# A change to a kernel

A Trainium2 kernel in Tile. Each change is traced through the code before it is run; then its result is given, and at the end why.

## The inputs

From the reference program:

~~~python
D_MODEL = 2048
BATCH = 1
SEQ = 256
DEPTH = 1
HEAD_DIM = 128
MIX_WIDTH = D_MODEL
A_HEADS = MIX_WIDTH // (2 * HEAD_DIM)
B_HEADS = MIX_WIDTH // (2 * HEAD_DIM)
A_WIDTH = A_HEADS * HEAD_DIM
B_WIDTH = B_HEADS * HEAD_DIM
DIFF_DIM = HEAD_DIM // 2
IN_WIDTH = 3 * A_WIDTH + 3 * B_WIDTH
DILATED_CONFIGS = ((128, 1), (512, 4), (2048, 16))
ROPE_THETA = 500000.0
ROPE_FRACTION = 4
D_FF = ((-(-8 * D_MODEL // 3) + 255) // 256) * 256
Q_BLOCK = 128
RMS_EPS = 1e-6
SUBLN_EPS = 1e-5
NEG_INF = -1e30
FOX_HEADS = 8
FOX_HD = 128
FOX_WIDTH = FOX_HEADS * FOX_HD
MLSTM_HEADS = 4
MLSTM_DQK = 128
MLSTM_DV = 256
MLSTM_QK_WIDTH = MLSTM_HEADS * MLSTM_DQK
MLSTM_V_WIDTH = MLSTM_HEADS * MLSTM_DV
MLSTM_CHUNK = 64
D_FF_2 = 5632
CONV_W = 3
EPS = 1e-6
OFF_FQ = 0
OFF_FK = OFF_FQ + FOX_WIDTH
OFF_FV = OFF_FK + FOX_WIDTH
OFF_FF = OFF_FV + FOX_WIDTH
OFF_MQ = OFF_FF + FOX_HEADS
OFF_MK = OFF_MQ + MLSTM_QK_WIDTH
OFF_MV = OFF_MK + MLSTM_QK_WIDTH
OFF_MO = OFF_MV + MLSTM_V_WIDTH
def setup_inputs(seed=0):
    out = dict(first_inputs(seed))
    for name, value in second_inputs(seed + 1).items():
        if name != "x":
            out[name + "_2"] = value
    return out
def setup_inputs(seed=0):
    import zlib
    import numpy as np
    out = dict(_drawn_inputs(seed))
    spreads = {}
    factors = {'lambda_qk': 8.0,
     'subln': 3.917,
     'norm_ffn': 3.302,
     'q_norm_g_2': 4.08,
     'k_norm_g_2': 3.201,
     'm_i_bias_2': 64.0,
     'conv_b_2': 4.135}
    for name, (base, spread) in spreads.items():
        noise = np.random.default_rng([zlib.crc32(name.encode()), seed]).standard_normal(out[name].shape)
        drawn = base * np.exp(spread * noise) if base else spread * noise
        out[name] = __import__('jax').numpy.asarray(drawn.astype(out[name].dtype))
    for name, factor in factors.items():
        out[name] = (out[name] * factor).astype(out[name].dtype)
    return out
~~~

## The kernel

This version passes the check below.

~~~python
import math
from contextlib import ExitStack
import numpy as np
import concourse.bass as bass
import concourse.tile as tile
from concourse import mybir
from concourse._compat import with_exitstack
F32 = mybir.dt.float32
F32R = mybir.dt.float32r
AF = mybir.ActivationFunctionType
ALU = mybir.AluOpType
AX = mybir.AxisListType
PSUM = bass.MemoryType.PSUM
P = 128
S = 256
D = 2048
KC = D // P
FF = 5632
FC = FF // P
HD = 128
EPS = 1e-6
SUBLN_EPS = 1e-5
LAM_INIT = 0.8 - 0.6 * math.exp(-0.3 * 0)
NEG = -1e30
WARM = 8
PARTS = ((0, 4), (4, 8), (8, 11))
N_SUM = 0
N_SUMD = 0
TT_BUFS = 1
N_SUMW = 0
G_ATTN, G_FFN, G_FINAL, G_N1, G_N2 = 0, 16, 32, 48, 64
G_MN, G_SUB, G_Q, G_K = 80, 88, 89, 90
G_CW = 91
G_CB = G_CW + 3 * 2 * FC
G_LQ = G_CB + 2 * FC
G_BIAS = G_LQ + 256
G_TOT = G_BIAS + 16
C_ID = 0
C_TRI = 128
C_CM = 384
C_CMT = 640
C_TOT = 896
R_MASK = 0
R_CA, R_SA, R_CB, R_SB = 512, 768, 1024, 1280
R_TOT = 1536
@with_exitstack
def body(ctx: ExitStack, tc: tile.TileContext, xT, xn, gfr, gp, cst, rst, w1, wo1, wgu, wd,
         wgate, wmo, wmv, wmq, wmk, wfox, wgs, wpr, wo2, wup, wd2, out):
    nc = tc.nc
    pe, act, dve, pool = nc.tensor, nc.scalar, nc.vector, nc.gpsimd
    cp = ctx.enter_context(tc.tile_pool(name="cp", bufs=1))
    xp = ctx.enter_context(tc.tile_pool(name="xp", bufs=8))
    rp = ctx.enter_context(tc.tile_pool(name="rp", bufs=3))
    sp = ctx.enter_context(tc.tile_pool(name="sp", bufs=4))
    np_ = ctx.enter_context(tc.tile_pool(name="np", bufs=1))
    psp = ctx.enter_context(tc.tile_pool(name="psp", bufs=8, space=PSUM))
    def raw_tile(src):
        t = rp.tile([P, 2048], F32, tag="raw", name="raw")
        n = src.shape[-1]
        nc.sync.dma_start(t[:, :n], src)
        return t
    def wtiles():
        wh = sp.tile([P, 1024], F32R, tag="wh", name="wh")
        wl = sp.tile([P, 1024], F32R, tag="wl", name="wl")
        return wh, wl
    def split(src, n):
        wh, wl = wtiles()
        act.copy(wh[:, :n], src)
        dve.tensor_sub(wl[:, :n], src, wh[:, :n].bitcast(F32))
        return wh, wl
    def bank(name="d"):
        t = psp.tile([P, 512], F32, tag="d", name=name)
        return t
    class Pair:
        def __init__(self, tag, pool_=xp):
            self.t = pool_.tile([P, 2, 2, S], F32R, tag=tag, name=tag)
            self.s = None
        def hi(self, j):
            return self.t[:, 0, j, :]
        def lo(self, j):
            return self.t[:, 1, j, :]
        def a(self, p, j, t):
            return self.t[:, p, j, t * P:(t + 1) * P]
        def put(self, j, src, scale=None):
            h, l = self.hi(j), self.lo(j)
            if scale is None:
                act.copy(h, src)
                dve.tensor_sub(l, src, h.bitcast(F32))
            else:
                act.activation(h, src, AF.Copy, scale=scale)
                dve.scalar_tensor_tensor(l, src, scale, h.bitcast(F32), op0=ALU.mult, op1=ALU.subtract)
        def put2(self, src):
            h, l = self.t[:, 0], self.t[:, 1]
            act.copy(h, src)
            dve.tensor_sub(l, src, h.bitcast(F32))
        def sums(self, stag, v):
            f = sx.tile([P, 4, P], F32, tag="sf", name="sf", bufs=2)
            a11, a12, a21, a22 = v[:, 0, 0:P], v[:, 1, 0:P], v[:, 0, P:S], v[:, 1, P:S]
            pool.tensor_sub(f[:, 0], a21, a22)
            pool.tensor_sub(f[:, 2], a11, a21)
            pool.tensor_sub(f[:, 1], f[:, 0], a11)
            pool.tensor_add(f[:, 3], a12, f[:, 1])
            s = sx.tile([P, 2, 4, P], F32R, tag=stag, name=stag)
            act.copy(s[:, 0], f)
            dve.tensor_sub(s[:, 1], f, s[:, 0].bitcast(F32))
            self.s = s
    def mm3(ps, ah, al, wh, wl, start, stop):
        pe.matmul(ps, ah, wh, start=start, stop=False)
        pe.matmul(ps, ah, wl, start=False, stop=False)
        pe.matmul(ps, al, wh, start=False, stop=stop)
    def mm_w(ps, wh, wl, pr, j, start, stop):
        pe.matmul(ps, wh, pr.t[:, :, j, :], start=start, stop=False)
        pe.matmul(ps[:, 0:S], wl, pr.hi(j), start=False, stop=stop)
    def wstat(ps, src, xs, first=True, last=True):
        raw = raw_tile(src)
        n = 2 * len(xs)
        h = (n + 1) // 2
        for a, b in ((0, h), (h, n)):
            wh, wl = split(raw[:, a * P:b * P], (b - a) * P)
            for k in range(a, b):
                o = (k - a) * P
                mm_w(ps, wh[:, o:o + P], wl[:, o:o + P], xs[k // 2], k % 2,
                     first and k == 0, last and k == n - 1)
    def xstat(src4, xr, pre=(), then=None):
        pp = (bank(), bank())
        for q in range(4):
            raw = pre[q] if q < len(pre) else raw_tile(src4[q])
            if then and q in then:
                then[q]()
            for h, kn in ((0, 1), (1, 1), (2, 2)) if pre and q == 0 else ((0, 2), (2, 2)):
                wh, wl = split(raw[:, h * 512:(h + kn) * 512], kn * 512)
                for kk in range(kn):
                    k = q * 4 + h + kk
                    a, b = wh[:, kk * 512:(kk + 1) * 512], wl[:, kk * 512:(kk + 1) * 512]
                    pr, j = xr[k // 2], k % 2
                    for t in range(2):
                        mm3(pp[t], pr.a(0, j, t), pr.a(1, j, t), a, b, k == 0, k == KC - 1)
        return pp
    def gemm(srcs, xs, n_sum):
        nk = len(xs)
        c = [[bank(), bank()], [bank(), bank()]]
        n_plain = nk - n_sum
        for i in range(n_plain):
            raw = raw_tile(srcs[i])
            for j in range(2):
                wh, wl = split(raw[:, j * 1024:(j + 1) * 1024], 1024)
                for t in range(2):
                    for n in range(2):
                        o = n * 512
                        mm3(c[t][n], xs[i].a(0, j, t), xs[i].a(1, j, t), wh[:, o:o + 512], wl[:, o:o + 512],
                            i == 0 and j == 0,
                            i == n_plain - 1 and j == 1 and (n_sum == 0 or (t == 1 and n == 1)))
        if n_sum == 0:
            return c, None
        p1, p5, p6, p7 = bank(), bank(), bank(), bank()
        p2, p3, p4 = c[0][0], c[0][1], c[1][0]
        for i in range(n_plain, nk):
            st, sp_ = i == n_plain, i == nk - 1
            raw = raw_tile(srcs[i])
            b11, b12, b21, b22 = (raw[:, o:o + 512] for o in (0, 512, 1024, 1536))
            tt = sx.tile([P, 4, 512], F32, tag="tt", name="tt", bufs=TT_BUFS)
            b1122 = raw.rearrange("p (a b) -> p a b", b=512)[:, 0:4:3, :]
            dve.tensor_add(tt[:, 0:2], b1122, b12.unsqueeze(1).to_broadcast([P, 2, 512]))
            dve.tensor_add(tt[:, 2], tt[:, 0], b22)
            dve.tensor_add(tt[:, 3], tt[:, 2], b21)
            pr = xs[i]
            s = pr.s
            def S_(q):
                return s[:, 0, q], s[:, 1, q]
            def A_(j, t):
                return pr.a(0, j, t), pr.a(1, j, t)
            wh, wl = split(b11, 512)
            mm3(p1, *A_(0, 0), wh[:, 0:512], wl[:, 0:512], st, sp_)
            wh, wl = split(raw[:, 1024:2048], 1024)
            mm3(p2, *A_(1, 0), wh[:, 0:512], wl[:, 0:512], n_plain == 0 and st, sp_)
            mm3(p3, *S_(3), wh[:, 512:1024], wl[:, 512:1024], n_plain == 0 and st, sp_)
            wh, wl = split(tt[:, 0:2].rearrange("p a b -> p (a b)"), 1024)
            mm3(p5, *S_(0), wh[:, 0:512], wl[:, 0:512], st, sp_)
            mm3(p7, *S_(2), wh[:, 512:1024], wl[:, 512:1024], st, sp_)
            wh, wl = split(tt[:, 2:4].rearrange("p a b -> p (a b)"), 1024)
            mm3(p6, *S_(1), wh[:, 0:512], wl[:, 0:512], st, sp_)
            mm3(p4, *A_(1, 1), wh[:, 512:1024], wl[:, 512:1024], n_plain == 0 and st, sp_)
        return c, (p1, p5, p6, p7)
    ET_BUFS = 10
    def et(name):
        t = sx.tile([P, 512], F32, tag="et", name=name, bufs=ET_BUFS)
        return t
    def parts(c, p):
        p1, p5, p6, p7 = p
        s1, x22, u2, u3, u4 = et("s1"), et("x22"), et("u2"), et("u3"), et("u4")
        act.copy(x22, c[1][1])
        act.copy(s1, p1)
        dve.tensor_add(u2, p6, s1)
        dve.tensor_add(u3, p7, u2)
        dve.tensor_sub(u4, u2, p5)
        return s1, x22, u2, u3, u4
    def blocks(c, p):
        if p is None:
            return c
        s1, x22, u2, u3, u4 = parts(c, p)
        o = [[et("c11"), et("c12")], [et("c21"), et("c22")]]
        dve.tensor_add(o[0][0], c[0][0], s1)
        dve.tensor_sub(o[0][1], c[0][1], u4)
        dve.tensor_add(o[1][0], c[1][0], u3)
        dve.tensor_sub(x22, x22, u3)
        dve.tensor_add(o[1][1], p[1], x22)
        return o
    def add_blocks(c, p, g):
        def r(t, n):
            o = g * 1024 + n * 512
            return resid[:, t, o:o + 512]
        if p is None:
            for t in range(2):
                for n in range(2):
                    dve.tensor_add(r(t, n), c[t][n], r(t, n))
            return
        s1, x22, u2, u3, u4 = et("s1"), None, et("u2"), et("u3"), et("u4")
        dve.tensor_add(r(1, 1), c[1][1], r(1, 1))
        act.copy(s1, p[0])
        pool.tensor_add(r(0, 0), r(0, 0), s1)
        dve.tensor_add(u2, p[2], s1)
        dve.tensor_add(u3, p[3], u2)
        dve.tensor_sub(u4, u2, p[1])
        pool.tensor_sub(r(0, 1), r(0, 1), u4)
        pool.tensor_add(r(1, 0), r(1, 0), u3)
        pool.tensor_sub(r(1, 1), r(1, 1), u3)
        dve.tensor_add(r(0, 0), c[0][0], r(0, 0))
        dve.tensor_add(r(0, 1), c[0][1], r(0, 1))
        dve.tensor_add(r(1, 0), c[1][0], r(1, 0))
        dve.tensor_add(r(1, 1), p[1], r(1, 1))
    def turned(srcs, i):
        ps = bank("tp")
        for j in range(2):
            for t in range(2):
                o = j * S + t * P
                f = (2 * i + j) * P
                pe.transpose(ps[:, o:o + P], srcs[t][:, f:f + P], ident)
        return ps.rearrange("p (j s) -> p j s", j=2)
    def pair_of(srcs, i, tag, gains=None, stag=None, pool_=xp):
        ps = turned(srcs, i)
        pr = Pair(tag, pool_)
        if stag is None and gains is None:
            pr.put2(ps)
        elif stag is None:
            for j in range(2):
                pr.put(j, ps[:, j], gains[j])
        else:
            v = sx.tile([P, 2, S], F32, tag="sv", name="sv", bufs=2)
            for j in range(2):
                if gains is None:
                    act.copy(v, ps)
                    break
                act.activation(v[:, j], ps[:, j], AF.Copy, scale=gains[j])
            pr.put2(v)
            pr.sums(stag, v)
        return pr
    def resid_cols(b):
        return [resid[:, t, b * 512:(b + 1) * 512] for t in range(2)]
    def resid_pairs(g, off, n_sum):
        out_ = []
        for b in (2 * g, 2 * g + 1):
            for i in range(2):
                k = 4 * b + 2 * i
                out_.append(pair_of(resid_cols(b), i, "x", [off(k), off(k + 1)],
                                    "sx" if k // 2 >= 8 - n_sum else None))
        return out_
    cst_t = cp.tile([P, C_TOT], F32, name="cst_t")
    gp_t = cp.tile([P, G_TOT], F32, name="gp_t")
    xin = cp.tile([P, 16 + KC * S], F32, name="xin")
    gx = xin[:, 0:16]
    xf = xin[:, 16:].rearrange("p (k s) -> p k s", k=KC)
    resid = xin[:, 16:].rearrange("p (t d) -> p t d", t=2)
    ones = cp.tile([P, P], F32, name="ones")
    dve.memset(ones, 1.0)
    ident = cst_t[:, C_ID:C_ID + P]
    tri = cst_t[:, C_TRI:C_TRI + S]
    cmask = cst_t[:, C_CM:C_CM + S]
    cmaskT = cst_t[:, C_CMT:C_CMT + S]
    def gain(off, k=0):
        return gp_t[:, off + k:off + k + 1]
    def rtok_from(ps, name, eps):
        r = np_.tile([P, 2], F32, tag=name, name=name)
        dve.tensor_scalar(r, ps, 1.0 / D, eps, op0=ALU.mult, op1=ALU.add)
        act.activation(r, r, AF.Sqrt)
        dve.reciprocal(r, r)
        return r
    def sumsq(acc):
        ps = bank()
        for t in range(2):
            pe.matmul(ps[:, t:t + 1], acc[:, t * P:(t + 1) * P], ones[:, 0:1], start=True, stop=True)
        return ps
    def row_squares(name):
        ss = np_.tile([P, 2, 4], F32, tag=name, name=name)
        def add(g, gf=None):
            for b in (2 * g, 2 * g + 1):
                for t in range(2):
                    v, q = resid_cols(b)[t], et("sq")
                    if gf is not None:
                        dve.tensor_mul(q, v, gf[:, b])
                        v = q
                    act.activation(q, v, AF.Square, accum_out=ss[:, t, b:b + 1])
        def done():
            r = np_.tile([P, 2], F32, tag=name + "s", name=name + "s")
            dve.tensor_reduce(r, ss, axis=AX.X, op=ALU.add)
            return r
        return add, done
    def resid_of(t, g):
        return resid[:, t, g * 1024:(g + 1) * 1024]
    def bcast(r, name):
        dg = np_.tile([P, S], F32, tag="dg", name="dg")
        for t in range(2):
            dve.tensor_scalar_mul(dg[:, t * P:(t + 1) * P], ident, r[:, t:t + 1])
        ps = bank()
        pe.matmul(ps[:, :S], ones, dg, start=True, stop=True)
        b = np_.tile([P, S], F32, tag=name, name=name)
        act.copy(b, ps[:, :S])
        return b
    warm = cp.tile([P, 1], F32, name="warm")
    act.copy(warm, ones[:, 0:1])
    pw = bank()
    for i in range(WARM):
        pe.matmul(pw[:, 0:P], ones, ones, start=True, stop=True)
    xr = []
    first = []
    sx = None
    raw0 = rp.tile([P, 2048], F32, tag="raw", name="raw")
    for a, b in ((0, 1), (1, 2), (2, 4), (4, 8), (8, 12), (12, 16)):
        lo = 0 if a == 0 else 16 + a * S
        nc.sync.dma_start(xin[:, lo:16 + b * S], xT[:, lo:16 + b * S])
        if b <= 4:
            nc.sync.dma_start(raw0[:, a * 512:b * 512], w1[0][0][:, a * 512:b * 512])
        for k in range(a, b):
            if k % 2 == 0:
                xr.append(Pair("x"))
            xr[-1].put(k % 2, xf[:, k, :], gx[:, k:k + 1])
        if b == 4:
            first.append(raw0)
        elif a in (4, 8):
            first.append(raw_tile(w1[0][a // 4]))
    y1 = []
    def ypair(ys, h=None):
        if len(ys) == ypair.n // 2:
            ys.append(Pair("y"))
        ypair.n += 1
        return ys[-1]
    ypair.n = 0
    with tc.tile_pool(name="a1", bufs=1) as ap1:
        rst_t = ap1.tile([P, R_TOT], F32, name="rst_t")
        maskA = rst_t[:, R_MASK:R_MASK + 512]
        pq = xstat(w1[0], xr, first)
        sqx = ap1.tile([P, 4, S], F32, tag="on", name="sqx")
        pool.tensor_mul(sqx, xf[:, 0:4], xf[:, 0:4])
        for i in range(1, 4):
            sqi = ap1.tile([P, 2, 4, S], F32, tag="qk", name="sqi", bufs=3)[:, 0]
            pool.tensor_mul(sqi, xf[:, 4 * i:4 * i + 4], xf[:, 4 * i:4 * i + 4])
            pool.tensor_add(sqx, sqx, sqi)
        for n in (2, 1):
            pool.tensor_add(sqx[:, 0:n], sqx[:, 0:n], sqx[:, n:2 * n])
        def consts():
            for d, src in ((cst_t, cst), (rst_t, rst), (gp_t, gp), (resid, xn)):
                tc.keep_in_program_order(nc.sync.dma_start(d, src))
        rl = []
        def r1_hook():
            rl.append(rtok_from(sumsq(sqx[:, 0])[:, 0:2], "rtok", EPS))
        pk = xstat(w1[1], xr, (), {1: consts, 2: r1_hook})
        r1 = rl[0]
        lqp = ap1.tile([P, 2, 64], F32, name="lqp")
        lqs = ap1.tile([P, 2], F32, name="lqs")
        nlam = ap1.tile([P, 1], F32, name="nlam")
        g08 = ap1.tile([P, 1], F32, name="g08")
        for i in range(2):
            o = G_LQ + i * 128
            dve.tensor_mul(lqp[:, i], gp_t[:, o:o + 64], gp_t[:, o + 64:o + 128])
        dve.tensor_reduce(lqs, lqp, axis=AX.X, op=ALU.add)
        act.activation(lqs, lqs, AF.Exp)
        dve.tensor_sub(nlam, lqs[:, 1:2], lqs[:, 0:1])
        dve.tensor_scalar_add(nlam, nlam, -LAM_INIT)
        dve.tensor_scalar_mul(g08, gain(G_SUB), 1.0 - LAM_INIT)
        def rope_T(pp, name, hb, r2, co, so):
            nat = ap1.tile([P, 2, 4, HD], F32, tag="nat", name="nat")
            for t in range(2):
                act.activation(nat[:, t], pp[t], AF.Copy, scale=r1[:, t:t + 1])
            v = nat.rearrange("p t h (c e) -> p t (h c) e", c=hb // 4)
            t1 = ap1.tile([P, 2, hb, 2 * r2], F32, tag="ro1", name="ro1")
            t2 = ap1.tile([P, 2, hb, 2 * r2], F32, tag="ro2", name="ro2")
            co = rst_t[:, co:co + 256].rearrange("p (t h e) -> p t h e", t=2, h=hb)
            so = rst_t[:, so:so + 256].rearrange("p (t h e) -> p t h e", t=2, h=hb)
            dve.tensor_mul(t1, v[:, :, :, 0:2 * r2], co)
            dve.tensor_mul(t2[:, :, :, 0:r2], v[:, :, :, r2:2 * r2], so[:, :, :, 0:r2])
            dve.tensor_mul(t2[:, :, :, r2:2 * r2], v[:, :, :, 0:r2], so[:, :, :, r2:2 * r2])
            dve.tensor_add(v[:, :, :, 0:2 * r2], t1, t2)
            dT = ap1.tile([P, 2, 4, S], F32R, tag="qk", name=name, bufs=3)
            for j in range(2):
                ps = bank()
                for h in range(2):
                    for t in range(2):
                        o = h * S + t * P
                        pe.transpose(ps[:, o:o + P], nat[:, t, 2 * j + h, :], ident)
                act.copy(dT[:, 0, 2 * j:2 * j + 2, :], ps)
                dve.tensor_sub(dT[:, 1, 2 * j:2 * j + 2, :], ps, dT[:, 0, 2 * j:2 * j + 2, :].bitcast(F32))
            return dT
        def scores(ps, qT, kT, h, lo, hi):
            for qt in range(2):
                o = ps[:, qt * S:(qt + 1) * S]
                for i, (a, b) in enumerate(((0, 0), (0, 1), (1, 0))):
                    pe.matmul(o, qT[lo:hi, a, h, qt * P:(qt + 1) * P], kT[lo:hi, b, h, :],
                              start=i == 0, stop=i == 2)
        def transpose4(sm, ps):
            for kt in range(2):
                for qt in range(2):
                    o = kt * S + qt * P
                    pe.transpose(ps[:, o:o + P], sm[:, qt, kt * P:(kt + 1) * P], ident)
            pT = ap1.tile([P, 2, S], F32, tag="pT", name="pT", bufs=2)
            act.copy(pT, ps)
            return pT
        def attn_a(qT, kT, v, h):
            ps = bank()
            scores(ps, qT, kT, h, 0, P)
            sm = ap1.tile([P, 2, S], F32, tag="sm", name="sm", bufs=3)
            dve.scalar_tensor_tensor(sm, ps, HD ** -0.5, maskA, op0=ALU.mult, op1=ALU.add)
            nm = ap1.tile([P, 2], F32, tag="nm", name="nm", bufs=4)
            dve.tensor_reduce(nm, sm, axis=AX.X, op=ALU.max, negate=True)
            den = ap1.tile([P, 2], F32, tag="den", name="den", bufs=4)
            for qt in range(2):
                act.activation(sm[:, qt], sm[:, qt], AF.Exp, bias=nm[:, qt:qt + 1],
                               accum_out=den[:, qt:qt + 1])
            dve.reciprocal(den, den)
            for qt in range(2):
                dve.tensor_scalar_mul(sm[:, qt], sm[:, qt], den[:, qt:qt + 1])
            pT = transpose4(sm, ps)
            po = ps
            for kt in range(2):
                pe.matmul(po[:, :S], v[:, kt, h, :], pT[:, kt, :], start=kt == 0, stop=kt == 1)
            ypair(y1).put(h % 2, po[:, :S])
        def attn_b(qT, kT, v, h, on, ss):
            smc, dnc = [], []
            for c in range(2):
                ps = bank()
                lo = 64 * c
                scores(ps, qT, kT, h, lo, lo + 64)
                nm = ap1.tile([P, 2], F32, tag="nm", name="nm", bufs=4)
                dve.tensor_reduce(nm, ps.rearrange("p (t s) -> p t s", t=2), axis=AX.X, op=ALU.max)
                dve.tensor_scalar_mul(nm, nm, -(64 ** -0.5))
                sm = ap1.tile([P, 2, S], F32, tag="sm", name="sm", bufs=3)
                den = ap1.tile([P, 2], F32, tag="den", name="den", bufs=4)
                for qt in range(2):
                    act.activation(sm[:, qt], ps[:, qt * S:(qt + 1) * S], AF.Exp,
                                   bias=nm[:, qt:qt + 1], scale=64 ** -0.5,
                                   accum_out=den[:, qt:qt + 1])
                dve.reciprocal(den, den)
                smc.append(sm)
                dnc.append(den)
            dve.tensor_scalar_mul(dnc[1], dnc[1], nlam[:, 0:1])
            for qt in range(2):
                dve.tensor_scalar_mul(smc[0][:, qt], smc[0][:, qt], dnc[0][:, qt:qt + 1])
                dve.scalar_tensor_tensor(smc[0][:, qt], smc[1][:, qt], dnc[1][:, qt:qt + 1],
                                         smc[0][:, qt], op0=ALU.mult, op1=ALU.add)
            aT = transpose4(smc[0], ps)
            po = ps
            for qt in range(2):
                for kt in range(2):
                    pe.matmul(po[:, qt * P:(qt + 1) * P], aT[:, kt, qt * P:(qt + 1) * P], v[:, kt, h, :],
                              start=kt == 0, stop=kt == 1)
            pv = po[:, :S].rearrange("p (t e) -> p t e", t=2)
            dve.tensor_copy(on[:, :, h, :], pv)
            for qt in range(2):
                sq = np_.tile([P, S], F32, tag="sqh", name="sqh", bufs=2)
                act.activation(sq[:, :P], pv[:, qt], AF.Square, accum_out=ss[:, qt, h:h + 1])
        for grp in range(4):
            isb = grp < 2
            if isb:
                hb, r2, co, so = 8, 8, R_CB, R_SB
            else:
                hb, r2, co, so = 4, 16, R_CA, R_SA
            if grp > 0:
                pq = xstat(w1[grp * 3], xr)
            qT = rope_T(pq, "qT", hb, r2, co, so)
            if grp > 0:
                pk = xstat(w1[grp * 3 + 1], xr)
            kT = rope_T(pk, "kT", hb, r2, co, so)
            pv = xstat(w1[grp * 3 + 2], xr)
            v = ap1.tile([P, 2, 4, HD], F32, tag="v", name="v")
            for t in range(2):
                act.activation(v[:, t], pv[t], AF.Copy, scale=r1[:, t:t + 1])
            if not isb:
                for h in range(4):
                    attn_a(qT, kT, v, h)
            else:
                on = ap1.tile([P, 2, 4, HD], F32, tag="on", name="on")
                ss = ap1.tile([P, 2, 4], F32, tag="ss", name="ss")
                for h in range(4):
                    attn_b(qT, kT, v, h, on, ss)
                dve.tensor_scalar(ss, ss, 1.0 / HD, SUBLN_EPS, op0=ALU.mult, op1=ALU.add)
                act.activation(ss, ss, AF.Sqrt)
                dve.reciprocal(ss, ss)
                for h in range(4):
                    for t in range(2):
                        dve.tensor_scalar_mul(on[:, t, h, :], on[:, t, h, :], ss[:, t, h:h + 1])
                    ps = bank()
                    for t in range(2):
                        pe.transpose(ps[:, t * P:(t + 1) * P], on[:, t, h, :], ident)
                    ypair(y1).put(h % 2, ps[:, :S], g08[:, 0:1])
        for half in range(2):
            for g in range(2):
                c, p = gemm(wo1[half][g], y1[4 * half:4 * half + 4], 0)
                add_blocks(c, p, g)
    sctx = ExitStack()
    sx = sctx.enter_context(tc.tile_pool(name="sx", bufs=max(1, N_SUM)))
    xr = []
    sq_add, sq_done = row_squares("sqa")
    for g in range(2):
        sq_add(g)
        xr += resid_pairs(g, lambda k: gain(G_FFN, k), N_SUM)
    rt = rtok_from(sq_done(), "rtok", EPS)
    gg = cp.tile([P, 16], F32, name="gg")
    dve.tensor_mul(gg, gp_t[:, G_FINAL:G_FINAL + 16], gp_t[:, G_N1:G_N1 + 16])
    xn_ = []
    sq1_add, sq1_done = row_squares("sqa")
    sq2_add, sq2_done = row_squares("sqb")
    for part, (ga, gb) in enumerate(PARTS):
        hs = []
        n_pairs = 2 * (gb - ga)
        for gi in range(ga, gb):
            c, p = gemm(wgu[gi], xr, N_SUM)
            o = blocks(c, p)
            ht = []
            for t in range(2):
                gt = et("gt")
                act.activation(gt, o[t][0], AF.Silu, scale=rt[:, t:t + 1])
                h = et("h")
                dve.scalar_tensor_tensor(h, o[t][1], rt[:, t:t + 1], gt, op0=ALU.mult, op1=ALU.mult)
                ht.append(h)
            for i in range(2):
                hs.append(pair_of(ht, i, "y", None, "sy" if len(hs) >= n_pairs - N_SUMD else None))
        for g in range(2):
            c, p = gemm([wd[g][2 * ga + i] for i in range(n_pairs)], hs, N_SUMD)
            add_blocks(c, p, g)
            if part == len(PARTS) - 1:
                sq1_add(g)
                xn_ += resid_pairs(g, lambda k: gg[:, k:k + 1], 0)
    xr = xn_
    gf = sx.tile([P, 4, 512], F32, tag="tt", name="gf", bufs=TT_BUFS)
    nc.sync.dma_start(gf, gfr)
    for g in range(2):
        sq2_add(g, gf)
    r3 = rtok_from(sq1_done(), "r3", EPS)
    t2 = np_.tile([P, 2], F32, tag="t2", name="t2")
    dve.tensor_mul(t2, r3, r3)
    dve.tensor_mul(t2, sq2_done(), t2)
    rt = rtok_from(t2, "rtok", EPS)
    dve.tensor_mul(rt, rt, r3)
    rb = bcast(rt, "rb")
    for t in range(2):
        dve.scalar_tensor_tensor(resid[:, t], resid[:, t], r3[:, t:t + 1], gf.rearrange("p a b -> p (a b)"),
                                 op0=ALU.mult, op1=ALU.mult)
    sctx.close()
    y2 = [None] * 8
    def y2put(k, src, scale=None):
        if y2[k // 2] is None:
            y2[k // 2] = Pair("y")
        y2[k // 2].put(k % 2, src, scale)
    with tc.tile_pool(name="a2", bufs=1) as ap2:
        def n4(name):
            t = ap2.tile([P, 1028], F32, tag="n4", name=name, bufs=9)
            return t
        wgh, wgl = split(raw_tile(wgate)[:, 0:KC * 32], KC * 32)
        pg = bank()
        for k in range(KC):
            o = k * 32
            pe.matmul(pg[0:32], wgh[:, o:o + 32], xr[k // 2].t[:, :, k % 2, :], start=k == 0, stop=False)
            pe.matmul(pg[0:32, 0:S], wgl[:, o:o + 32], xr[k // 2].hi(k % 2), start=False, stop=k == KC - 1)
        zT = ap2.tile([32, S], F32, tag="ev", name="zT", bufs=2)
        act.copy(zT, pg[0:32, S:2 * S])
        dve.tensor_add(zT, pg[0:32, 0:S], zT)
        pz = bank()
        for t in range(2):
            pe.transpose(pz[:, t * 32:(t + 1) * 32], zT[:, t * P:(t + 1) * P], ident[0:32, 0:32])
        z = ap2.tile([P, 2, 16], F32, name="z")
        for t in range(2):
            dve.scalar_tensor_tensor(z[:, t], pz[:, t * 32:t * 32 + 16], rt[:, t:t + 1],
                                     gp_t[:, G_BIAS:G_BIAS + 16], op0=ALU.mult, op1=ALU.add)
        mn = ap2.tile([P, 2, 16], F32, name="mn")
        e = ap2.tile([P, 2, 16], F32, name="e")
        u1 = ap2.tile([P, 2, 16], F32, name="u1")
        ln = ap2.tile([P, 2, 16], F32, name="ln")
        lf = ap2.tile([P, 2, 64], F32, name="lf")
        dve.memset(lf, 0.0)
        dve.tensor_scalar_min(mn, z, 0.0)
        dve.scalar_tensor_tensor(e, mn, -2.0, z, op0=ALU.mult, op1=ALU.add)
        act.activation(e, e, AF.Exp, scale=-1.0)
        dve.tensor_scalar_add(u1, e, 1.0)
        act.activation(ln, u1, AF.Ln)
        dve.scalar_tensor_tensor(e, u1, -1.0, e, op0=ALU.add, op1=ALU.subtract)
        dve.reciprocal(u1, u1)
        dve.tensor_mul(e, e, u1)
        dve.tensor_sub(ln, ln, e)
        for i in range(2):
            dve.tensor_sub(lf[:, :, 32 * i:32 * i + 16], mn, ln)
        pf = bank()
        pe.matmul(pf[:, 0:32], tri[:, 0:P], lf[:, 0, 0:32], start=True, stop=True)
        pe.matmul(pf[:, 32:64], tri[:, P:S], lf[:, 0, 0:32], start=True, stop=False)
        pe.matmul(pf[:, 32:64], tri[:, 0:P], lf[:, 1, 0:32], start=False, stop=True)
        Fn = ap2.tile([P, 2, 32], F32, name="Fn")
        dve.tensor_copy(Fn, pf[:, 0:64].rearrange("p (t h) -> p t h", t=2))
        pf = bank()
        pe.matmul(pf[0:64, 0:S], lf[:, 0], tri, start=True, stop=False)
        pe.matmul(pf[0:64, P:S], lf[:, 1], tri[:, 0:P], start=False, stop=True)
        oh = ap2.tile([64, 16], F32R, name="oh")
        for i in range(2):
            dve.tensor_copy(oh[32 * i:32 * i + 32], ident[32 * i:32 * i + 32, 32 * i:32 * i + 16])
        def onehot(j):
            return oh[:, j:j + 1].to_broadcast([64, P])
        def neg_stack(name, src, rep):
            t = ap2.tile([64, 384], F32R, name=name)
            for i in rep:
                n = S if i else P
                d = t[:, i:i + n]
                act.activation(d, src[:, :n], AF.Copy, scale=-1.0)
                dve.scalar_tensor_tensor(d[32:64], src[32:64, :n], -1.0, d[32:64].bitcast(F32),
                                         op0=ALU.mult, op1=ALU.subtract)
            return t
        nF = neg_stack("nF", pf[0:64, 0:S], (0, P))
        an = ap2.tile([P, 2, 64], F32, name="an")
        dve.memset(an, 0.0)
        for i in range(2):
            dve.tensor_sub(an[:, :, 32 * i:32 * i + 4], z[:, :, 8:12], Fn[:, :, 12:16])
        pf = bank()
        for t in range(2):
            pe.transpose(pf[0:64, t * P:(t + 1) * P], an[:, t], ident)
        ga_ = ap2.tile([64, 384], F32, tag="pT", name="ga_", bufs=2)
        gb_ = ap2.tile([64, 384], F32, tag="pT", name="gb_", bufs=2)
        dve.memset(ga_[:, 0:P], 0.0)
        dve.memset(gb_[:, 0:P], 0.0)
        dve.tensor_scalar_max(ga_[:, P:384], pf[0:64, 0:S], 0.0)
        for sh in (1, 2, 4, 8, 16, 32, 64, 128):
            dve.tensor_max(gb_[:, P:384], ga_[:, P:384], ga_[:, P - sh:384 - sh])
            ga_, gb_ = gb_, ga_
        nG = neg_stack("nG", ga_[:, P:384], (P,))
        pf = bank()
        for t in range(2):
            pe.transpose(pf[:, t * 32:(t + 1) * 32], ga_[0:32, P + t * P:P + (t + 1) * P], ident[0:32, 0:32])
        enm = ap2.tile([P, 2, 4], F32, name="enm")
        dve.tensor_add(enm, pf[:, 0:64].rearrange("p (t h) -> p t h", t=2)[:, :, 0:4], Fn[:, :, 12:16])
        act.activation(enm, enm, AF.Exp, scale=-1.0)
        mo, va = [], []
        for j in range(2):
            pp = xstat(wmo[j], xr)
            m = n4("mo")[:, 0:1024].rearrange("p (t h e) -> p t h e", t=2, h=2)
            for t in range(2):
                act.activation(m[:, t], pp[t].rearrange("p (h e) -> p h e", h=2), AF.Sigmoid,
                               scale=rt[:, t:t + 1])
            mo.append(m)
        for j in range(2):
            pp = xstat(wmv[j], xr)
            m = n4("va").rearrange("p (t h e) -> p t h e", t=2, h=2)
            dve.memset(m[:, :, :, 256:257], 1.0)
            for t in range(2):
                act.activation(m[:, t, :, 0:256], pp[t].rearrange("p (h e) -> p h e", h=2), AF.Copy,
                               scale=rt[:, t:t + 1])
            va.append(m)
        mT = []
        for w in (wmq, wmk):
            m = n4("mT")[:, 0:1024].rearrange("p (h s) -> p h s", h=4)
            for j in range(4):
                ps = bank()
                wstat(ps, w[j], xr)
                t = ap2.tile([P, S], F32, tag="ev", name="ev", bufs=2)
                act.copy(t, ps[:, S:2 * S])
                dve.tensor_add(t, ps[:, 0:S], t)
                dve.tensor_mul(m[:, j], t, rb)
            mT.append(m)
        mqT, mkT = mT
        mss = ap2.tile([P, 2, 4], F32, name="mss")
        def mlstm(j):
            pgm = bank()
            pe.matmul(pgm[:, :S], onehot(j), nG[:, P:384], start=True, stop=True)
            w = ap2.tile([P, 384], F32, tag="sm", name="w", bufs=3)
            dve.tensor_add(w[:, 0:S], pgm[:, 0:S], cmaskT)
            dve.tensor_add(w[:, S:384], pgm[:, P:S], cmaskT[:, 0:P])
            act.activation(w[:, 0:S], w[:, 0:S], AF.Exp, bias=an[:, 0, j:j + 1])
            act.activation(w[:, S:384], w[:, S:384], AF.Exp, bias=an[:, 1, j:j + 1])
            ps = bank()
            pe.matmul(ps[:, 0:S], mkT[:, j, 0:P], mqT[:, j, :], start=True, stop=True)
            pe.matmul(ps[:, S:384], mkT[:, j, P:S], mqT[:, j, P:S], start=True, stop=True)
            dve.scalar_tensor_tensor(w, ps[:, 0:384], HD ** -0.5, w, op0=ALU.mult, op1=ALU.mult)
            for t in range(2):
                po = (pgm, ps)[t]
                if t == 0:
                    pe.matmul(po[:, :257], w[:, 0:P], va[j // 2][:, 0, j % 2], start=True, stop=True)
                else:
                    pe.matmul(po[:, :257], w[:, P:S], va[j // 2][:, 0, j % 2], start=True, stop=False)
                    pe.matmul(po[:, :257], w[:, S:384], va[j // 2][:, 1, j % 2], start=False, stop=True)
                rd = ap2.tile([P, 1], F32, tag="rd", name="rd", bufs=4)
                dve.tensor_scalar(rd, po[:, 256:257], -1.0, enm[:, t, j:j + 1],
                                  op0=ALU.mult, op1=ALU.max)
                dve.tensor_max(rd, po[:, 256:257], rd)
                dve.reciprocal(rd, rd)
                sq = np_.tile([P, S], F32, tag="sqh", name="sqh", bufs=2)
                act.activation(sq, po[:, :S], AF.Square, scale=rd[:, 0:1], accum_out=mss[:, t, j:j + 1])
                m = mo[j // 2][:, t, j % 2]
                dve.scalar_tensor_tensor(m, po[:, :S], rd[:, 0:1], m, op0=ALU.mult, op1=ALU.mult)
        for j in range(4):
            mlstm(j)
        dve.tensor_scalar(mss, mss, 1.0 / 256, EPS, op0=ALU.mult, op1=ALU.add)
        act.activation(mss, mss, AF.Sqrt)
        dve.reciprocal(mss, mss)
        for j in range(4):
            for t in range(2):
                m = mo[j // 2][:, t, j % 2]
                dve.tensor_scalar_mul(m, m, mss[:, t, j:j + 1])
            for hf in range(2):
                ps = bank()
                for t in range(2):
                    pe.transpose(ps[:, t * P:(t + 1) * P], mo[j // 2][:, t, j % 2, hf * P:(hf + 1) * P], ident)
                y2put(8 + j * 2 + hf, ps[:, :S], gain(G_MN, j * 2 + hf))
        gqs = ap2.tile([P, 1], F32, name="gqs")
        dve.tensor_scalar_mul(gqs, gain(G_Q), HD ** -0.5)
        def head_norm_T(pp, name, g):
            nat = n4("nat")[:, 0:1024].rearrange("p (t h e) -> p t h e", t=2, h=4)
            for t in range(2):
                act.activation(nat[:, t], pp[t], AF.Copy, scale=rt[:, t:t + 1])
            ss = ap2.tile([P, 2, 4], F32, tag="fss", name="fss", bufs=2)
            for t in range(2):
                for h in range(4):
                    sq = np_.tile([P, S], F32, tag="sqh", name="sqh", bufs=2)
                    act.activation(sq[:, :P], nat[:, t, h], AF.Square, accum_out=ss[:, t, h:h + 1])
            dve.tensor_scalar(ss, ss, 1.0 / HD, EPS, op0=ALU.mult, op1=ALU.add)
            act.activation(ss, ss, AF.Sqrt)
            dve.reciprocal(ss, ss)
            for t in range(2):
                for h in range(4):
                    dve.tensor_scalar_mul(nat[:, t, h], nat[:, t, h], ss[:, t, h:h + 1])
            dT = n4(name)[:, 0:1024].rearrange("p (h s) -> p h s", h=4)
            for j in range(2):
                ps = bank()
                for h in range(2):
                    for t in range(2):
                        o = h * S + t * P
                        pe.transpose(ps[:, o:o + P], nat[:, t, 2 * j + h], ident)
                act.activation(dT[:, 2 * j:2 * j + 2], ps, AF.Copy, scale=g)
            return dT
        def fox(qT, kT, v, grp, h):
            hh = grp * 4 + h
            ps = bank()
            pe.matmul(ps[:, 0:384], onehot(hh), nF, start=True, stop=False)
            pe.matmul(ps[:, 0:P], qT[:, h, 0:P], kT[:, h, 0:P], start=False, stop=False)
            pe.matmul(ps[:, P:384], qT[:, h, P:S], kT[:, h, :], start=False, stop=True)
            sm = ap2.tile([P, 384], F32, tag="sm", name="sm", bufs=3)
            dve.scalar_tensor_tensor(sm[:, 0:P], ps[:, 0:P], Fn[:, 0, hh:hh + 1], cmask[:, P:S],
                                     op0=ALU.add, op1=ALU.add)
            dve.scalar_tensor_tensor(sm[:, P:384], ps[:, P:384], Fn[:, 1, hh:hh + 1], cmask,
                                     op0=ALU.add, op1=ALU.add)
            nm = ap2.tile([P, 2], F32, tag="nm", name="nm", bufs=3)
            den = ap2.tile([P, 2], F32, tag="den", name="den", bufs=3)
            rng = ((0, P), (P, 384))
            for qt, (a, b) in enumerate(rng):
                dve.tensor_reduce(nm[:, qt:qt + 1], sm[:, a:b], axis=AX.X, op=ALU.max, negate=True)
                act.activation(sm[:, a:b], sm[:, a:b], AF.Exp, bias=nm[:, qt:qt + 1],
                               accum_out=den[:, qt:qt + 1])
            dve.reciprocal(den, den)
            for qt, (a, b) in enumerate(rng):
                dve.tensor_scalar_mul(sm[:, a:b], sm[:, a:b], den[:, qt:qt + 1])
            pt = ps
            for i in range(3):
                pe.transpose(pt[:, i * P:(i + 1) * P], sm[:, i * P:(i + 1) * P], ident)
            pT = ap2.tile([P, 384], F32, tag="pT", name="pT", bufs=2)
            act.copy(pT, pt[:, 0:384])
            po = ps
            pe.matmul(po[:, :S], v[:, 0, h], pT[:, 0:S], start=True, stop=False)
            pe.matmul(po[:, P:S], v[:, 1, h], pT[:, S:384], start=False, stop=True)
            y2put(hh, po[:, :S])
        for grp in range(2):
            qT = head_norm_T(xstat(wfox[grp * 3], xr), "qT", gqs[:, 0:1])
            kT = head_norm_T(xstat(wfox[grp * 3 + 1], xr), "kT", gain(G_K))
            pv = xstat(wfox[grp * 3 + 2], xr)
            v = n4("v")[:, 0:1024].rearrange("p (t h e) -> p t h e", t=2, h=4)
            for t in range(2):
                act.activation(v[:, t], pv[t], AF.Copy, scale=rt[:, t:t + 1])
            for h in range(4):
                fox(qT, kT, v, grp, h)
    sctx = ExitStack()
    sx = sctx.enter_context(tc.tile_pool(name="sy", bufs=max(1, N_SUM)))
    mr = []
    ET_BUFS = 6
    with tc.tile_pool(name="mg", bufs=8) as mp:
        for b in range(4):
            c, p = gemm(wgs[b], xr, 0)
            gs = [[None, None], [None, None]]
            for t in range(2):
                for n in range(2):
                    gs[t][n] = mp.tile([P, 512], F32, tag="gs", name="gs")
                    act.activation(gs[t][n], c[t][n], AF.Sigmoid, scale=rt[:, t:t + 1])
            ms = []
            pp = [[bank(), bank()], [bank(), bank()]]
            for i in (1, 0):
                for q in range(2):
                    raw = raw_tile(wpr[b][i][q])
                    for h in range(2):
                        wh, wl = split(raw[:, h * 1024:(h + 1) * 1024], 1024)
                        for kk in range(2):
                            k = 4 * q + 2 * h + kk
                            pr, o = y2[4 * i + k // 2], kk * 512
                            for t in range(2):
                                mm3(pp[t][i], pr.a(0, kk, t), pr.a(1, kk, t), wh[:, o:o + 512], wl[:, o:o + 512],
                                    k == 0, k == 7)
                for t in range(2):
                    dve.tensor_mul(gs[t][i], pp[t][i], gs[t][i])
            for t in range(2):
                m = et("m")
                pool.tensor_add(m, gs[t][0], gs[t][1])
                ms.append(m)
            for i in range(2):
                mr.append(pair_of(ms, i, "m", None, "sx" if len(mr) >= 8 - N_SUMW else None, mp))
        xr = []
        sq_add, sq_done = row_squares("sqa")
        for g in range(2):
            c, p = gemm(wo2[g], mr, N_SUMW)
            add_blocks(c, p, g)
            sq_add(g)
            xr += resid_pairs(g, lambda k: gain(G_N2, k), 0)
        rt = rtok_from(sq_done(), "rtok", EPS)
        rb = bcast(rt, "rb")
    sctx.close()
    sctx = ExitStack()
    sx = sctx.enter_context(tc.tile_pool(name="sz", bufs=max(1, N_SUMD)))
    ET_BUFS = 6
    with tc.tile_pool(name="f2", bufs=1) as fp:
        def conv(n):
            ps = bank()
            wstat(ps, wup[n], xr)
            t = fp.tile([P, S], F32, tag="ev", name="ev", bufs=3)
            act.copy(t, ps[:, S:2 * S])
            dve.tensor_add(t, ps[:, 0:S], t)
            u = fp.tile([P, S], F32, tag="u", name="u", bufs=2)
            dve.tensor_mul(u, t, rb)
            o = fp.tile([P, S], F32, tag="cv", name="cv", bufs=4)
            cw = G_CW + 3 * n
            act.activation(o, u, AF.Identity, scale=gain(cw, 2), bias=gain(G_CB, n))
            dve.scalar_tensor_tensor(o[:, 1:], u[:, :S - 1], gain(cw, 1), o[:, 1:],
                                     op0=ALU.mult, op1=ALU.add)
            dve.scalar_tensor_tensor(o[:, 2:], u[:, :S - 2], gain(cw, 0), o[:, 2:],
                                     op0=ALU.mult, op1=ALU.add)
            return o
        for part, (ga, gb) in enumerate(PARTS):
            hs = []
            n_pairs = 2 * (gb - ga)
            for i in range(n_pairs):
                pr = Pair("y")
                hv = fp.tile([P, 2, S], F32, tag="hv", name="hv", bufs=2)
                for j in range(2):
                    n = 4 * ga + 2 * i + j
                    g = conv(n)
                    act.activation(g, g, AF.Silu)
                    u = conv(FC + n)
                    dve.tensor_mul(hv[:, j], u, g)
                pr.put2(hv)
                if i >= n_pairs - N_SUMD:
                    pr.sums("sy", hv)
                hs.append(pr)
            for g in range(2):
                c, p = gemm([wd2[g][2 * ga + i] for i in range(n_pairs)], hs, N_SUMD)
                add_blocks(c, p, g)
                if part == len(PARTS) - 1:
                    for t in range(2):
                        nc.scalar.dma_start(out[:, t, g * 1024:(g + 1) * 1024], resid_of(t, g))
    sctx.close()
def _xt(w, c0, n):
    return w[:, c0:c0 + n].reshape(4, 4, P, n).transpose(0, 2, 1, 3).reshape(4, P, 4 * n)
def _wt(w):
    k, m = w.shape
    return np.ascontiguousarray(w.reshape(k // P, P, m // P, P).transpose(2, 1, 0, 3)).reshape(m // P, P, k)
def _pairs(w):
    k, m = w.shape
    a = w.reshape(k // 256, 2, P, m // 1024, 1024).transpose(3, 0, 2, 1, 4)
    return np.ascontiguousarray(a).reshape(m // 1024, k // 256, P, 2048)
def _dn(w):
    return np.ascontiguousarray(_pairs(w))
def _zip(a, b):
    k, m = a.shape
    return np.stack([a.reshape(k, m // 512, 512), b.reshape(k, m // 512, 512)], 2).reshape(k, 2 * m)
def _cols(v):
    return np.ascontiguousarray(v.reshape(-1, P).T)
def _rope(rot, rep):
    inv = (np.float64(500000.0) ** (-np.arange(0, rot, 2, dtype=np.float64) / rot)).astype(np.float32)
    ang = (np.arange(S, dtype=np.float32)[:, None] * inv[None, :]).astype(np.float64)
    c, s = np.cos(ang).astype(np.float32), np.sin(ang).astype(np.float32)
    cc, ss = np.concatenate([c, c], 1), np.concatenate([-s, s], 1)
    def lay(a):
        a = np.broadcast_to(a.reshape(2, P, 1, rot), (2, P, rep, rot)).transpose(1, 0, 2, 3)
        return a.reshape(P, 2 * rep * rot)
    return lay(cc), lay(ss)
def _consts():
    i = np.arange(P)
    idt = np.eye(P, dtype=np.float32)
    tri = (i[:, None] <= np.arange(S)[None, :]).astype(np.float32)
    low = np.where(i[None, :] <= i[:, None], 0.0, NEG).astype(np.float32)
    zero = np.zeros((P, P), np.float32)
    cst = np.concatenate([idt, tri, zero, low, low.T, zero], 1)
    t = np.arange(S)
    dist = t[:, None] - t[None, :]
    cnt = (np.abs(dist) <= 64).astype(int) + (dist % 4 == 0) + (dist % 16 == 0)
    mask = np.where(cnt > 0, np.log(np.maximum(cnt, 1)), NEG).astype(np.float32)
    mask = mask.reshape(2, P, S).transpose(1, 0, 2).reshape(P, 2 * S)
    rst = np.concatenate([mask, *_rope(32, 4), *_rope(16, 8)], 1)
    return np.ascontiguousarray(cst), np.ascontiguousarray(rst)
def kernel(**inputs):
    import concourse.bacc as _bacc
    from concourse.bass_utils import run_bass_kernel_spmd as _run
    a = {k: np.asarray(v) for k, v in inputs.items()}
    w = {k: v[0] for k, v in a.items() if v.ndim == 3 and k != "x"}
    arr = {}
    arr["xT"] = np.concatenate([
        _cols(a["norm_attn"][0]), a["x"][0].T.reshape(KC, P, S).transpose(1, 0, 2).reshape(P, KC * S)], 1)
    arr["xn"] = a["x"][0].reshape(2, P, D).transpose(1, 0, 2)
    arr["gfr"] = np.broadcast_to(a["norm_final"][None], (P, D)).reshape(P, 4, 512)
    bias = np.concatenate([a["fox_f_bias_2"][0], a["m_i_bias_2"][0], a["m_f_bias_2"][0]])
    cw = w["conv_w_2"].reshape(3, 2 * FC, P).transpose(2, 1, 0).reshape(P, 6 * FC)
    arr["gp"] = np.ascontiguousarray(np.concatenate([
        _cols(a["norm_attn"][0]), _cols(a["norm_ffn"][0]), _cols(a["norm_final"]),
        _cols(a["norm1_g_2"][0]), _cols(a["norm2_g_2"][0]), _cols(a["m_norm_g_2"][0].reshape(-1)),
        _cols(a["subln"][0]), _cols(a["q_norm_g_2"][0]), _cols(a["k_norm_g_2"][0]),
        cw, _cols(a["conv_b_2"][0]),
        np.broadcast_to(w["lambda_qk"].reshape(1, 256), (P, 256)),
        np.broadcast_to(bias[None], (P, 16))], 1))
    arr["cst"], arr["rst"] = _consts()
    w1 = []
    for base in (3072, 3584, 0, 512):
        w1 += [_xt(w["w_in"], base + j * 1024, 512) for j in range(3)]
    arr["w1"] = np.stack(w1)
    arr["wo1"] = np.stack([_pairs(w["w_out"][1024:]), _pairs(w["w_out"][:1024])])
    arr["wgu"] = _pairs(_zip(w["w_gate"], w["w_up"]))
    arr["wd"] = _pairs(w["w_down"])
    w2 = w["w_in_2"]
    gate = np.concatenate([w2[:, 3072:3080], w2[:, 6152:6160], np.zeros((D, 16), np.float32)], 1)
    arr["wgate"] = np.ascontiguousarray(gate.reshape(KC, P, 32).transpose(1, 0, 2)).reshape(P, KC * 32)
    arr["wmo"] = np.stack([_xt(w2, 5128 + j * 512, 512) for j in range(2)])
    arr["wmv"] = np.stack([_xt(w2, 4104 + j * 512, 512) for j in range(2)])
    arr["wmq"], arr["wmk"] = _wt(w2[:, 3080:3592]), _wt(w2[:, 3592:4104])
    arr["wfox"] = np.stack([_xt(w2, g * 512 + j * 1024, 512) for g in range(2) for j in range(3)])
    arr["wgs"] = _pairs(_zip(w2[:, 6160:8208], w2[:, 8208:]))
    arr["wpr"] = np.stack([np.stack([x[:, b * 512:(b + 1) * 512].reshape(2, 4, P, 512).transpose(0, 2, 1, 3).reshape(2, P, 2048)
                                     for x in (w["w_proj_a_2"], w["w_proj_m_2"])]) for b in range(4)])
    arr["wo2"], arr["wup"], arr["wd2"] = _pairs(w["w_out_2"]), _wt(w["w_up_2"]), _pairs(w["w_down_2"])
    nc = _bacc.Bacc("TRN2", target_bir_lowering=False, num_devices=1)
    feeds, args = {}, {}
    for name, v in arr.items():
        v = np.ascontiguousarray(v)
        feeds[f"in_{name}"] = v
        args[name] = nc.dram_tensor(f"in_{name}", v.shape, mybir.dt.from_np(v.dtype), kind="ExternalInput").ap()
    args["out"] = nc.dram_tensor("out_0", (P, 2, D), F32, kind="ExternalOutput").ap()
    with tile.TileContext(nc, schedule_with_timeline_sim=True) as tc:
        body(tc, **args)
    r = _run(nc, [feeds], core_ids=[0])
    o = np.asarray(r.results[0]["out_0"])
    return np.ascontiguousarray(o.transpose(1, 0, 2).reshape(1, S, D))
~~~

## The check

Each version is built for the chip and then run in the instruction-level simulator with its race detector on. The run must end, and the outputs must be finite and agree with the reference within bounds. A version can fail by a data race, a semaphore race, a deadlock, NaN or inf, wrong values, a read of memory that it has not written, or a refusal by the build. The simulator fills memory that was never written with NaN and refuses most reads of bytes that still belong to an earlier tile. Tile gives a tile its slot at its first write; tiles of one tag take their slots in the order in which the code first writes them, while other ready work may be reordered; a deadlock over slots is found when the kernel is built.

## Change 1, to the kernel above

~~~diff
--- before.py
+++ after.py
@@ -24,8 +24,8 @@
 NEG = -1e30
 WARM = 8
 PARTS = ((0, 4), (4, 8), (8, 11))
-N_SUM = 0
-N_SUMD = 0
+N_SUM = 3
+N_SUMD = 3
 TT_BUFS = 1
 N_SUMW = 0
 G_ATTN, G_FFN, G_FINAL, G_N1, G_N2 = 0, 16, 32, 48, 64
~~~

### Trace

1. Hunk 1 sets `N_SUM = 3` and `N_SUMD = 3`. It alters:
   - the default bufs of pools `sx`, `sy`, `sz` (now 3);
   - pairs 5 to 7 of the first `resid_pairs`, and the last three pairs of each `hs`, which now call `sums`;
   - `gemm` on `wgu`, `wd`, `wd2`, which now opens banks p1, p5, p6, p7;
   - the `p`-not-None branches of `blocks` and `add_blocks`;
   - the new tags `sx`, `sy`, `sf`, `sv`, and tag `tt` inside `gemm`.

2. Does SBUF still fit? All in bytes per partition.
   - `cp` = 3584+2880+16448+512+32+64 = 23520.
   - `xp` is 2 tags × 8 × 4096 = 65536; `rp` 24576; `sp` 32768; `np` about 4320. The base is 150720.
   - Pool `sx`: tag sx 12288, sy 12288, sf 4096, sv 4096, tt 8192, et 20480, together 61440.
   - The total is 212160. The Trainium skill's SBUF page gives 224 − 16 KiB, about 208 KiB, so only about 650 bytes remain.
   - The unchanged merge stage holds et 6×2048, gs 8×2048 and m 8×4096, also 61440 over the same base. The new peak equals one that was already placed.
   - `sz` with `f2` is 36864+13312 = 50176, which is smaller.

3. Are there enough banks? `c` takes four and `p` four, against `bufs=8`. First writes run c00, c01, c10, c11, then p1, p5, p7, p6 at i = 5. The next bank is `bank("tp")`. It needs a bank that `parts`/`blocks` have read, and those reads wait only on finished matmuls. In `add_blocks` every read likewise precedes the next bank's writer. No cycle.

4. Can `et` (10 slots) lock up in a `wgu` trip? First writes: x22, s1, u2, u3, u4, c11, c12, c21, c22, gt0 make ten. h0, gt1 and h1 each need a slot that an earlier tile has freed: x22 is last read by `dve.tensor_add(o[1][1], p[1], x22)`, already issued; s1 is read by u2 and c11, u2 by u3 and u4. All readers precede. `add_blocks` takes four, fitting six in `sz`.

5. Sum slots. Tag sx is written three times and lives to the last `wgu`, with three slots; the final `resid_pairs(..., 0)` adds none. Tag sy is written three times per part; part 1's first write waits for both `wd` gemms of part 0, which come earlier in PE order. `tt` has one slot; its last readers are the two splits of the same trip. `gf` takes it after the last gemm.

6. Accumulation flags. For `wgu`, nk = 8 and n_plain = 5: start at i=0, j=0; at i=4, j=1 only t=1, n=1 stops, closing c11. c00, c01, c10 continue as p2, p3, p4 with start False, and stop at i=7. p1, p5, p6, p7 start at i=5. For the third part nk = 6, n_plain = 3, same pattern. Each group owns its bank, so no `first_mm` clears another group's bits.

7. Is the algebra right? `_pairs` puts j before the 1024 columns, so raw quarters are b11, b12, b21, b22; `[:, 0:4:3]` gives b11 and b22. The sums: f0 = a21−a22, f2 = a11−a21, f1 = f0−a11, f3 = a12+f1. tt: b11+b12, b22+b12, b11+b12+b22, all four.
   - u2 = p6+p1 = (a21−a22)(b11+b12+b22) − a11(b12+b22).
   - u4 = u2−p5 = (a21−a22)b22 − a11(b12+b22); p3−u4 = a11b12+a12b22. Correct.
   - u3 = u2+p7 = (a21−a22)b11 − a22(b12+b22); p4+u3 = a21b11+a22b21. Correct.
   - p5−u3 = a21b12+a22b22. Correct.
   - p1+p2 = a11b11+a12b12's partner term a12b21, the first block.

8. The last line of step 7 is worded badly: C11 = a11b11+a12b21 = p1+p2, and `c[0][0]` plus s1 gives it. `add_blocks` has the same signs: −u4 on (0,1), +u3 on (1,0), −u3 and +p[1] on (1,1), with c11 added first.

9. Operands. In the branches that this change enables, Pool touches only v, f, resid and et tiles, all SBUF. Each DVE add has at most one PSUM input: u2 reads p6 with s1 copied by ACT, x22 is copied before `tensor_sub`. `s` is F32R, with its high and low parts both written before a matmul reads them. In `pair_of`, v is filled by two scaled activations or by one copy, then read; every f quarter is written before `act.copy(s[:, 0], f)`.

10. Precision: sums are formed in fp32 and split into high and low parts as before; cancellation adds a few bits of error at most, in 3 of 8 pairs. The bounds are not printed.

11. No fault stands. The riskiest addition is the 61440-byte pool, closed by the equal merge-stage total; next is the added rounding, which the split contains. The forecast is a pass.

Verdict before the run: it passes the check (chance of passing: 90 in 100).

### Result

The version passed the check.

## Why change 1 passed

A near version deadlocked:

~~~text
DeadlockException: Deadlock detected!
Tile sy_4626 (needed by I-4627, InstTensorCopy from kernel.py::104) is waiting for a slot of tag 'sy' (without tag= or offset=, a tile's tag is its name) of pool 'sx' (bufs=1); all of that tag's slots are held by sy_4324.
Tile wh_4934 (needed by I-4936, InstTensorCopy from kernel.py::68) is waiting for a slot of tag 'wh' (without tag= or offset=, a tile's tag is its name) of pool 'sp' (bufs=4); all of that tag's slots are held by wh_4881, wh_4891, wh_4901, wh_4924.
[cut]
~~~

From that version to this one:

~~~diff
--- before.py
+++ after.py
@@ -25,5 +25,5 @@
 WARM = 8
 PARTS = ((0, 4), (4, 8), (8, 11))
-N_SUM = 0
+N_SUM = 3
 N_SUMD = 3
 TT_BUFS = 1
~~~

It holds because each tag's slot count matches the tiles that must live together. `sums` allocates `s` with no `bufs=`, so tags `sx` and `sy` take the default of pool `sx`, `bufs=max(1, N_SUM)`, now 3. The `sy` tiles in pool `sx` obey `N_SUMD`, yet that pool is sized by `N_SUM`. That mismatch is the place most likely to break.

Part 0 has eight pairs, and pairs 5, 6 and 7 each write one `sy`. The first is last read by the `wd` gemm for g = 1. The g = 0 gemm comes before it and also needs pairs 6 and 7. All three tiles must therefore be live at once, and three slots suffice.

The near version had `N_SUM = 0`, so pool `sx` had bufs 1 while `N_SUMD = 3` still asked for three. Its message says so: `sy_4626` waits for a slot of tag 'sy' of pool 'sx' (bufs=1), held by `sy_4324`. That these are the second and first `sy` of one part is likely; the message does not name the part. The blocked `wh_4934` is likely a consequence.

The rule comes from the code and the message: tiles alive together under one tag need that many slots. The build stopped there, so no program reached a chip.

The trace in hindsight. Steps 2 and 5 decide it. Step 2 charges tag `sy` 12288 bytes, three slots of 4096. Step 5 counts "Tag sy is written three times" per part. Step 5 states three slots only for `sx` and never says that `N_SUM`, not `N_SUMD`, sizes pool `sx`, which holds these `sy` tiles. The last step ranks space first, although the slot count is what the near version broke.

Recounted: 150720 + 61440 = 212160, leaving about 650 of about 212,800; the ten `et` first writes and the Strassen-like sums agree.

Step 7 is badly worded, though not wrong in value, at "a12b12's partner term a12b21": p1+p2 is a11b11 + a12b21, as step 8 corrects.

Step 10 is false for the third part at "in 3 of 8 pairs": that part has six pairs, as step 6 says, so its `wd` and `wd2` gemms use sums in 3 of 6. Step 10 also rested on bounds that are not printed. The pass settles that doubt, and the space doubt, for the check only.

To carry over. When a constant raises the number of tiles kept alive until a later gemm, and they are allocated with no `bufs=`, find the pool that holds their tag and check that its bufs expression uses that same constant or is at least as large.
